# A change to a kernel

A Trainium2 kernel in Tile. Each change is traced through the code before it is run; then its result is given, and at the end why.

## The inputs

From the reference program:

~~~python
D_MODEL = 1024
BATCH = 1
SEQ = 1024
DEPTH = 1
DEC_BATCH = 1
DEC_SEQ = 64
PAST_LEN = 512
CHUNK = 64
EPS = 1e-6
D_PLE = 256
D_FF = 3072
FFN_CONV = 3
D_LRU = 512
LRU_HEADS = 8
LRU_HEAD_DIM = D_LRU // LRU_HEADS
LRU_CONV = 4
LRU_C = 8.0
GLA_HEADS = 4
GLA_DK = 64
GLA_DV = 128
GLA_KEY = GLA_HEADS * GLA_DK
GLA_VAL = GLA_HEADS * GLA_DV
GLA_RANK = 16
GLA_TAU = 16.0
SSD_HEADS = 8
SSD_HEAD_DIM = 64
SSD_INNER = SSD_HEADS * SSD_HEAD_DIM
SSD_GROUPS = 2
SSD_STATE = 128
SSD_CONV = 4
SSD_XBC = SSD_INNER + 2 * SSD_GROUPS * SSD_STATE
D_MIX = D_LRU + GLA_VAL + SSD_INNER
IN_WIDTHS = (D_LRU, D_LRU, GLA_KEY, GLA_KEY, GLA_VAL, GLA_VAL, GLA_RANK, SSD_INNER, SSD_XBC, SSD_HEADS)
D_IN = D_LRU * 2 + GLA_KEY * 2 + GLA_VAL * 2 + GLA_RANK + SSD_INNER + SSD_XBC + SSD_HEADS
kernel_name = "hybrid_streaming_encoder_step"
_first_inputs = setup_inputs
_narrow_inputs = setup_inputs
~~~

The reference program's inputs, by name, type and shape:

~~~text
x_prompt: float32 [1, 1024, 1024]
x_sample: float32 [1, 64, 1024]
state_lru_conv: float32 [1, 1, 3, 512]
state_lru_h: float32 [1, 1, 512]
state_gla: float32 [1, 1, 4, 64, 128]
state_ssd_conv: float32 [1, 1, 3, 1024]
state_ssd: float32 [1, 1, 8, 64, 128]
state_ffn_conv: float32 [1, 1, 2, 3072]
p_prompt: float32 [1, 1, 1024, 256]
p_sample: float32 [1, 1, 64, 256]
norm_mix: float32 [1, 1024]
w_in: float32 [1, 1024, 4120]
lru_conv_w: float32 [1, 4, 512]
lru_conv_b: float32 [1, 512]
lru_w_r: float32 [1, 8, 64, 64]
lru_b_r: float32 [1, 512]
lru_w_i: float32 [1, 8, 64, 64]
lru_b_i: float32 [1, 512]
lru_lambda: float32 [1, 512]
gla_w_lr: float32 [1, 16, 256]
gla_b_lr: float32 [1, 256]
gla_norm: float32 [1, 512]
ssd_conv_w: float32 [1, 4, 1024]
ssd_conv_b: float32 [1, 1024]
ssd_dt_bias: float32 [1, 8]
ssd_a_log: float32 [1, 8]
ssd_d: float32 [1, 8]
ssd_norm: float32 [1, 512]
w_out: float32 [1, 1536, 1024]
norm_ffn: float32 [1, 1024]
ffn_w_gate: float32 [1, 1024, 3072]
ffn_w_up: float32 [1, 1024, 3072]
ffn_conv_w: float32 [1, 3, 3072]
ffn_conv_b: float32 [1, 3072]
ffn_w_down: float32 [1, 3072, 1024]
norm_ple: float32 [1, 1024]
ple_w_gate: float32 [1, 1024, 1024]
ple_w_proj: float32 [1, 256, 1024]
norm_final: float32 [1024]
~~~

## The kernel

This version passes the check below. Parts that the changes do not touch are left out, as marked.

~~~python
import itertools
from contextlib import ExitStack
import concourse.bass as bass
import concourse.tile as tile
from concourse import mybir
from concourse.masks import make_identity
from concourse._compat import with_exitstack
F32 = mybir.dt.float32
F32R = mybir.dt.float32r
I32 = mybir.dt.int32
AF = mybir.ActivationFunctionType
OP = mybir.AluOpType
AX = mybir.AxisListType
PSUM = bass.MemoryType.PSUM
DRAM = bass.MemoryType.DRAM
D = 1024
KD = 8
EPS = 1e-6
CH = [(0, 384), (384, 384), (768, 320)]
NC = len(CH)
TOK = 1088
SEGS = [[(0, 384)], [(0, 384)], [(0, 256), (256, 64)]]
BLK = [(b // 3, (b % 3) * 128, 128) for b in range(8)] + [(2, 256, 64)]
FF = 3072
GF = 4
HF = 544
HI = 272
NP = 9
GP = 3
def f32(ap):
    return ap.bitcast(F32)
@with_exitstack
def trunk(ctx: ExitStack, tc: tile.TileContext, I, O):
    nc = tc.nc
    V, A, G, PE, SY = nc.vector, nc.scalar, nc.gpsimd, nc.tensor, nc.sync
    const = ctx.enter_context(tc.tile_pool(name="const", bufs=1))
    wpool = ctx.enter_context(tc.tile_pool(name="wpool", bufs=3))
    qst, xst, pst = ExitStack(), ExitStack(), ExitStack()
    xnq = qst.enter_context(tc.tile_pool(name="xnq", bufs=1))
    xnp = xst.enter_context(tc.tile_pool(name="xnp", bufs=1))
    mmp = pst.enter_context(tc.tile_pool(name="mmp", bufs=3, space=PSUM))
    smp = pst.enter_context(tc.tile_pool(name="smp", bufs=4, space=PSUM))
    smps = [smp]
    post = ExitStack()
    pop = post.enter_context(tc.tile_pool(name="pop", bufs=1, space=PSUM))
    mmps = [mmp]
    dram = ctx.enter_context(tc.tile_pool(name="dram", bufs=1, space=DRAM))
    mmn = itertools.count()
    def mm_tile():
        pool = mmps[next(mmn) % len(mmps)]
        return pool.tile([128, 512], F32, tag="mm", name="mm")
    def sm_tile():
        return smps[0].tile([128, 512], F32, tag="sm", name="sm")
    A.preload_act_table_set("sqrt_and_others")
    ident = const.tile([128, 128], F32, name="ident")
    make_identity(nc, ident)
    ones = const.tile([128, 128], F32, name="ones")
    G.memset(ones, 1.0)
    cmst = ExitStack()
    cm = cmst.enter_context(tc.tile_pool(name="cm", bufs=1, side="right"))
    tri = cm.tile([128, 128], F32, name="tri")
    G.affine_select(out=tri, in_=ones, pattern=[[1, 128]], compare_op=OP.is_ge, fill=0.0, base=0,
                    channel_multiplier=-1)
    cmask = cm.tile([128, 2, 64], I32, name="cmask")
# ... lines 65 to 67 left out
    eps = const.tile([128, 1], F32, name="eps")
    G.memset(eps, EPS)
    one = const.tile([128, 1], F32, name="one")
    G.memset(one, 1.0)
    par = {}
    def load_pack(i, pack, pool=const):
        n = sum(m for _, m in pack)
        rows = pool.tile([128, 128], F32, tag="rows", name="rows", bufs=1)
        cols = const.tile([128, n], F32, name=f"cols{i}")
# ... lines 77 to 83 left out
        ps = sm_tile()
        PE.transpose(ps[:, :n], rows[:n, :], ident[:n, :n])
        V.tensor_copy(cols, ps[:, :n])
    def start(gen):
        next(gen)
        return gen
    def end(gen):
        for _ in gen:
            pass
    wslots = {"pools": [wpool], "n": 0}
    def unit_load(ap):
        kt, cols = ap.shape[0] // 128, ap.shape[1]
        raw = wpool.tile([128, kt, cols], F32, tag="wr", name="wr", bufs=2)
        SY.dma_start(raw, ap.rearrange("(k p) n -> p k n", p=128))
        return raw
    def unit_split(raw):
        pool = wslots["pools"][wslots["n"] % len(wslots["pools"])]
        wslots["n"] += 1
        hi = pool.tile(list(raw.shape), F32R, tag="wh", name="wh")
        lo = pool.tile(list(raw.shape), F32R, tag="wl", name="wl")
        split(hi, lo, raw)
        return hi, lo
    def unit(ap):
        return unit_split(unit_load(ap))
    lanes = []
    def lane(gen):
        lanes.append([gen, 0])
        return gen
    def tick():
        for e in list(lanes):
            if e[1] > 0:
                e[1] -= 1
            else:
                try:
                    e[1] = next(e[0]) - 1
                except StopIteration:
                    lanes.remove(e)
    def finish(*gens):
        while any(not gens or e[0] in gens for e in lanes):
            tick()
    def mm3(out, terms):
        n = 3 * len(terms)
        every = 8 if n % 8 == 0 else 6
        k = 0
        for wh, wl, xh, xl in terms:
            for w, x in ((wh, xh), (wh, xl), (wl, xh)):
                PE.matmul(out, w, x, start=(k == 0), stop=(k == n - 1))
                k += 1
                if k % every == 0:
                    tick()
    def act_tiles(c):
        w = CH[c][1]
        h = xnp.tile([128, 4, w], F32R, tag=f"h{c}", name=f"h{c}")
        l = xnp.tile([128, 4, w], F32R, tag=f"l{c}", name=f"l{c}")
        return h, l
    def act_rows():
        hl = [xnq.tile([128, 4, TOK], F32R, tag=n, name=n) for n in ("qh", "ql")]
        return [tuple(t[:, :, t0:t0 + w] for t in hl) for t0, w in CH]
    def split(h, l, x):
        A.activation(h, x, AF.Copy)
        V.tensor_sub(l, x, f32(h))
    def feat_terms(u, xs, m, nk, k0=0):
        hi, lo = u
        r = []
        for k in range(nk):
            h, l = xs[(k0 + k) // 4]
            r.append((hi[:, k, m * 128:(m + 1) * 128], lo[:, k, m * 128:(m + 1) * 128],
                      h[:, (k0 + k) % 4, :], l[:, (k0 + k) % 4, :]))
        return r
    def sumsq(pool, c, tot, k, x, scratch=None):
        w = CH[c][1]
        if k == 0:
            if pool is not None:
                tot = pool.tile([128, w], F32, tag=f"nr_t{c}", name="nr_t")
            A.activation(tot, x, AF.Square)
        else:
            sq = sm_tile()[:, :w] if scratch is None else scratch
            A.activation(sq, x, AF.Square)
            V.tensor_add(tot, tot, sq)
        return tot
    def rstd(c, tot, dim):
        w = CH[c][1]
        ps = sm_tile()
        PE.matmul(ps[:, :w], ones, tot, start=True, stop=True)
        A.activation(tot, ps[:, :w], AF.Sqrt, bias=eps, scale=1.0 / dim)
        V.reciprocal(tot, tot)
        return tot
    xsp = [dram.tile([128, KD, w], F32, name=f"xsp{c}") for c, (t0, w) in enumerate(CH)]
    def tokens(name, b):
        lead = "a b t d -> (a b t) d" if name == "p" else "b t d -> (b t) d"
        if b < 8:
            return I[name + "_prompt"].rearrange(lead)[b * 128:(b + 1) * 128, :]
        return I[name + "_sample"].rearrange(lead)
    xn = [list(p) for p in zip([act_tiles(c) for c in range(NC)], act_rows())]
    ypool, p0st = ExitStack(), ExitStack()
    yq = ypool.enter_context(tc.tile_pool(name="yq", bufs=1))
    p0 = p0st.enter_context(tc.tile_pool(name="ph0", bufs=2))
    end(load_pack(0, [("norm_mix", 8)], p0))
    xts = {}
    def xload(b):
        L = BLK[b][2]
        xts[b] = p0.tile([128, D], F32, tag="xt", name="xt", bufs=4)
        SY.dma_start(xts[b][:L, :], tokens("x", b))
    def xblock(b):
        c, off, L = BLK[b]
        sl = slice(off, off + L)
        xt = xts.pop(b)
        x = p0.tile([128, KD, 128], F32, tag="x", name="x", bufs=3)
        sq = x.rearrange("p k t -> p (k t)")
        ss = p0.tile([128, 1], F32, tag="ss", name="ss")
        if b in (0, 2):
            V.scalar_tensor_tensor(sq[:L], xt[:L], 1.0, xt[:L], op0=OP.mult, op1=OP.mult, accum_out=ss[:L])
        else:
            A.activation(sq[:L], xt[:L], AF.Square, accum_out=ss[:L])
        A.activation(ss[:L], ss[:L], AF.Sqrt, bias=eps[:L], scale=1.0 / D)
        V.reciprocal(ss[:L], ss[:L])
        yield 1
# ... lines 201 to 203 left out
        for q in range(2):
            ps = mm_tile() if c == 0 and q else sm_tile()
            for k in range(4):
                PE.transpose(ps[:, k * 128:k * 128 + L], xt[:L, (4 * q + k) * 128:(4 * q + k + 1) * 128],
# ... lines 208 to 210 left out
        rb = p0.tile([128, 128], F32, tag="rb", name="rb")
        A.activation(rb[:, :L], pr[:, :L], AF.Copy)
        for q, ps in enumerate(pss):
            t = p0.tile([128, 4, 128], F32, tag="xg", name="xg", bufs=4)
# ... lines 215 to 220 left out
        for q, ps in enumerate(pss):
            A.activation(x[:, 4 * q:4 * q + 4, :L], ps.rearrange("p (k t) -> p k t", k=4)[:, :, :L], AF.Copy)
        A.dma_start(xsp[c][:, :, sl], x[:, :, :L])
    def xchunk(c):
        bs = [b for b in range(9) if BLK[b][0] == c]
        for b in bs:
            yield from xblock(b)
            if b + 3 in range(6, 9):
                xload(b + 3)
            yield 1
    W = I["w_in"][0]
# ... lines 232 to 235 left out
    outp = yq.tile([128, 80], F32, name="outp")
    qk = [yq.tile([128, 4, w], F32, name=f"qk{c}") for c, (t0, w) in enumerate(CH)]
    lr = yq.tile([80, 384], F32, name="lr")
    dtm = yq.tile([128, 9, 8], F32, name="dtm")
    G.memset(dtm, 0.0)
    swst = ExitStack()
    sw = swst.enter_context(tc.tile_pool(name="sw", bufs=1))
    smw = sw.tile([128, KD, 40], F32, name="smw")
    smh = sw.tile([128, KD, 104], F32R, name="smh")
# ... lines 245 to 252 left out
    def proj(u, c):
        ps = mm_tile()
        mm3(ps[:, :CH[c][1]], feat_terms(u, xn[c], 0, KD))
        return ps
    def qk_in(i, u=None):
        if u is None:
            u = unit(W[:, 1024 + 128 * i:1152 + 128 * i])
        for c in range(NC):
            A.activation(qk[c][:, i, :], proj(u, c)[:, :CH[c][1]], AF.Copy)
            yield c
    def lrdt_in():
        for c, (t0, w) in enumerate(CH):
# ... lines 265 to 271 left out
            dr = sw.tile([40, w], F32, tag="dr", name="dr", bufs=2)
            A.activation(dr, ps[:40, :w], AF.Copy)
            V.tensor_add(lr[32 * c:32 * c + 16, :w], dr[:16, :], ps[64:80, :w])
            V.tensor_add(dr[32:40, :], dr[32:40, :], ps[96:104, :w])
            lane(dt_turn(c, dr))
            yield c
    def dt_turn(c, dr):
        yield 3
        for b in range(9):
            bc, off, L = BLK[b]
            if bc == c:
                ps = sm_tile()
                PE.transpose(ps[:L, :8], dr[32:40, off:off + L], ident[32:40, 32:40])
                V.tensor_copy(dtm[:L, b, :], ps[:L, :8])
    def xchunks():
        for c in (1, 2):
            xl = lane(xchunk(c))
            yield c
            finish(xl)
        yield NC
    def run(*units):
        for _ in zip(*units):
            pass
# ... lines 295 to 300 left out
    def softplus(x, u, z, s):
        A.activation(u, x, AF.Abs)
        A.activation(u, u, AF.Exp, scale=-1.0)
        V.tensor_scalar(z, u, 2.0, None, op0=OP.add)
        V.reciprocal(z, z)
# ... lines 306 to 312 left out
        V.tensor_scalar(x, x, 0.0, None, op0=OP.max)
        V.scalar_tensor_tensor(x, s, 2.0, x, op0=OP.mult, op1=OP.add)
    scw = const.tile([128, 32], F32, name="scw")
    scb = const.tile([128, 8], F32, name="scb")
    gnh, brh, bih, c4, c4m, *spl = [const.tile([128, 4], F32, name=n) for n in (
        "gnh", "brh", "bih", "c4", "c4m", "spl_u", "spl_z", "spl_s")]
    def parameters():
        yield 12
        end(pack1)
        for t, nm in ((scw, "ssd_conv_w"), (scb, "ssd_conv_b"), (gnh, "gla_norm"), (brh, "lru_b_r"), (bih, "lru_b_i")):
            V.tensor_scalar(t, par[nm], 0.5, None, op0=OP.mult)
        yield 1
        V.tensor_scalar(c4, par["lru_lambda"], -1.0, None, op0=OP.mult)
        softplus(c4, *spl)
        V.tensor_scalar(c4, c4, 2.0, None, op0=OP.mult)
        V.tensor_scalar(c4m, c4, -2.0, None, op0=OP.mult)
# ... lines 329 to 334 left out
    mx = mixst.enter_context(tc.tile_pool(name="mx", bufs=1, side="right", reuse_waits="tile"))
    ysp = [dram.tile([128, 4, w], F32, name=f"ysp{c}") for c, (t0, w) in enumerate(CH)]
    lst = ExitStack()
    lp = lst.enter_context(tc.tile_pool(name="lp", bufs=1, side="right", reuse_waits="tile"))
    hsp = [dram.tile([128, 4, w], F32, name=f"hsp{c}") for c, (t0, w) in enumerate(CH)]
    bd = {}
    for nm in ("lru_w_r", "lru_w_i"):
        t = lp.tile([128, 4, 128], F32, name=nm + "_bd")
# ... lines 343 to 347 left out
    def padded(pool, tag, c, width, ps, prev, state, bufs):
        w = CH[c][1]
        pd = width - 1
        raw = pool.tile([128, w + 2 * pd], F32, tag=tag, name=tag, bufs=bufs)
        if c == 0:
            G.memset(raw[:, 0:pd], 0.0)
        else:
            G.tensor_copy(raw[:, 0:pd], prev)
        starts = []
        o = 0
        for i, (s, n) in enumerate(SEGS[c]):
            if i:
                G.tensor_copy(raw[:, o:o + pd], state)
            A.activation(raw[:, o + pd:o + pd + n], ps[:, s:s + n], AF.Copy)
            starts.append(o)
            o += pd + n
        return raw, starts
    def conv(out, raw, starts, c, width, wcol, bias):
        for (s, n), o in zip(SEGS[c], starts):
            A.activation(out[:, s:s + n], raw[:, o:o + n], AF.Identity, bias=bias, scale=wcol(0))
            for j in range(1, width):
                V.scalar_tensor_tensor(out[:, s:s + n], raw[:, o + j:o + j + n], wcol(j), out[:, s:s + n],
                                       op0=OP.mult, op1=OP.add)
    def tails(raw, starts, c, pd, dst_p, dst_s):
        if c == NC - 1:
            for (s, n), o, dst in zip(SEGS[c], starts, (dst_p, dst_s)):
                G.tensor_copy(dst, raw[:, o + n:o + n + pd])
    hprev = {}
    def lru(t):
        u = unit(W[:, 128 * t:128 * t + 128])
        prev = None
        for c, (t0, w) in enumerate(CH):
            ps = proj(u, c)
            raw, st = padded(lp, "lraw", c, 4, ps, prev, par["state_lru_conv"][:, t::4], 2)
            prev = raw[:, 384:387] if c < 2 else None
            tails(raw, st, c, 3, outp[:, t:t + 9:4], outp[:, 12 + t:12 + t + 9:4])
            xc = lp.tile([128, w], F32, tag="l_xc", name="l_xc", bufs=3)
# ... lines 385 to 388 left out
    def lru_rest(t, c, xc):
# ... lines 390 to 396 left out
        s = lp.tile([128, w], F32, tag="l_s", name="l_s", bufs=2)
        ig = lp.tile([128, w], F32, tag="l_i", name="l_i", bufs=2)
        rc = lp.tile([128, w], F32, tag="l_r", name="l_r", bufs=2)
        a = lp.tile([128, w], F32, tag="l_a", name="l_a", bufs=2)
        A.activation(s, pr[:, :w], AF.Tanh, bias=brh[:, t:t + 1], scale=0.5)
        A.activation(ig, pi[:, :w], AF.Tanh, bias=bih[:, t:t + 1], scale=0.5)
        A.activation(rc, s, AF.Exp, bias=c4m[:, t:t + 1], scale=c4m[:, t:t + 1])
        A.activation(s, s, AF.Tanh, bias=c4[:, t:t + 1], scale=c4[:, t:t + 1])
        yield 2
        V.scalar_tensor_tensor(ig, ig, 1.0, xc, op0=OP.add, op1=OP.mult)
        V.scalar_tensor_tensor(a, rc, 1.0, s, op0=OP.add, op1=OP.mult)
        V.tensor_scalar(a, a, -1.0, 1.0, op0=OP.mult, op1=OP.add)
        A.activation(s, s, AF.Sqrt)
        yield 1
        V.scalar_tensor_tensor(rc, rc, 1.0, s, op0=OP.add, op1=OP.mult)
        V.scalar_tensor_tensor(ig, ig, 0.5, rc, op0=OP.mult, op1=OP.mult)
        hh = lp.tile([128, w], F32, tag="l_h", name="l_h", bufs=3)
        for i, (o, n) in enumerate(SEGS[c]):
            init = par["state_lru_h"][:, t:t + 1] if i else (0.0 if c == 0 else hprev[t])
            V.tensor_tensor_scan(hh[:, o:o + n], a[:, o:o + n], ig[:, o:o + n], init, op0=OP.mult, op1=OP.add)
        hprev[t] = hh[:, 383:384] if c < 2 else None
        if c == NC - 1:
            G.tensor_copy(outp[:, 24 + t:25 + t], hh[:, 255:256])
            G.tensor_copy(outp[:, 28 + t:29 + t], hh[:, 319:320])
        SY.dma_start(hsp[c][:, t, :], hh)
    def ssd_tiles(tag):
        return [mx.tile([128, 2, w], F32, tag=f"{tag}{c}", name=f"{tag}{c}") for c, (t0, w) in enumerate(CH)]
    def ssd_in(ti, dst, m):
        u = unit(W[:, 3088 + 128 * ti:3216 + 128 * ti])
        prev = None
        for c, (t0, w) in enumerate(CH):
            ps = proj(u, c)
            raw, st = padded(mx, "raw", c, 4, ps, prev, par["state_ssd_conv"][:, ti::8], 2)
            if c < NC - 1:
                prev = mx.tile([128, 3], F32, tag="halo", name="halo", bufs=4)
# ... lines 432 to 435 left out
            th = mx.tile([128, w], F32, tag="th", name="th")
# ... lines 437 to 439 left out
    def ssd_group(g, xs, bc):
        S = None
        hs = slice(4 * g, 4 * g + 4)
        def decays(b):
            cb = ms.tile([128, 4, 128], F32, tag="s_cb", name="s_cb", bufs=2)
            SY.dma_start(cb, bass.AP(tensor=cumd.tensor, offset=cumd.offset + (b * 8 + 4 * g) * 128,
                                     ap=[[0, 128], [128, 4], [1, 128]]))
            return cb
        nextcb = decays(0)
        yield 3
        for b, (c, off, L) in enumerate(BLK):
            sl = slice(off, off + L)
            X = xs[c]
            cb = nextcb
            if b == 8:
# ... lines 455 to 457 left out
                S = ms.tile([128, 4, 64], F32, tag="s_S", name="s_S", bufs=2)
# ... lines 459 to 465 left out
            dc = ms.tile([128, 4, 128], F32, tag="s_dc", name="s_dc")
# ... lines 467 to 470 left out
            xd = ms.tile([128, 4, 64], F32, tag="s_xd", name="s_xd")
            V.tensor_mul(xd[:L], ps[:L, :256].rearrange("p (h e) -> p h e", h=4),
                         dtm[:L, b, hs, None].to_broadcast([L, 4, 64]))
            bt = ms.tile([128, 128], F32, tag="s_bt", name="s_bt")
            if S is not None:
                A.activation(cb[:, :, :L], cb[:, :, :L], AF.Exp)
            A.activation(bt[:L], ps[:L, 256:384], AF.Copy)
            A.activation(dc[:L, :, :L], dc[:L, :, :L], AF.Exp)
            xw = ms.tile([128, 4, 64], F32, tag="s_xw", name="s_xw")
# ... lines 480 to 495 left out
            if b == 7:
                s0 = ms.tile([128, 2, 128], F32, tag="s_s0", name="s_s0")
# ... lines 498 to 500 left out
            Sn = ms.tile([128, 4, 64], F32, tag="s_S", name="s_S", bufs=2)
            if S is None:
                V.tensor_copy(Sn, pd3)
            else:
                V.tensor_mul(Sn, S, elast[:, b, hs, None].to_broadcast([128, 4, 64]))
                V.tensor_add(Sn, Sn, pd3)
            S = Sn
# ... lines 508 to 513 left out
            if b >= 7:
# ... lines 515 to 518 left out
                so = ms.tile([128, 2, 128], F32, tag="s_xw", name="s_so")
                A.activation(so.rearrange("p t s -> p (t s)"), ps[:, :256], AF.Copy)
                dst = O["p_ssd" if b == 7 else "s_ssd"][0, 0, 4 * g:4 * g + 4].rearrange(
                    "(t h) p s -> (h p) t s", t=2)
                SY.dma_start(dst, so)
    wlr = cm.tile([80, 256], F32, name="wlr")
    for c in range(NC):
        SY.dma_start(wlr[32 * c:32 * c + 16, :], I["gla_w_lr"][0])
    pack2 = start(load_pack(2, [("norm_ffn", 8), ("norm_ple", 8), ("ffn_conv_b", 24), ("state_ffn_conv", 48)]))
# ... lines 528 to 536 left out
    sd = sdst.enter_context(tc.tile_pool(name="sd", bufs=1, reuse_waits="tile"))
    dcol = const.tile([128, 4], F32, name="dcol")
# ... lines 539 to 542 left out
    dtb = sd.tile([128, 8], F32, name="dtb")
    nea = sd.tile([128, 8], F32, name="nea")
# ... lines 545 to 550 left out
    softplus(dtm, *[sd.tile([128, 9, 8], F32, name=f"spd{i}") for i in range(3)])
    dA = mx.tile([128, 9, 8], F32, name="dA")
    V.tensor_mul(dA, dtm, rb(nea))
    G.memset(dA[64:128, 8, :], 0.0)
    cum = mx.tile([128, 9, 8], F32, name="cum")
    wend = mx.tile([128, 9, 8], F32, name="wend")
    elast = mx.tile([128, 9, 8], F32, name="elast")
    ps = sm_tile()
    PE.matmul(ps[:, :72], tri, dA.rearrange("p b h -> p (b h)"), start=True, stop=True)
    V.tensor_copy(cum.rearrange("p b h -> p (b h)"), ps[:, :72])
    ps = sm_tile()
# ... lines 562 to 565 left out
    ps = sm_tile()
    PE.transpose(ps[:72, :128], cum.rearrange("p b h -> p (b h)"), ident)
    cumT = sd.tile([72, 128], F32, name="cumT")
    V.tensor_copy(cumT, ps[:72, :128])
    cumd = dram.tile([72, 128], F32, name="cumd")
# ... lines 571 to 580 left out
    yp = ypool.enter_context(tc.tile_pool(name="yp", bufs=1, reuse_waits="tile"))
    msst = ExitStack()
    ms = msst.enter_context(tc.tile_pool(name="ms", bufs=1, reuse_waits="tile"))
# ... lines 584 to 586 left out
    vp = vst.enter_context(tc.tile_pool(name="vp", bufs=1, reuse_waits="tile"))
    vb = [vp.tile([128, 512], F32, name=f"vb{b}") for b in range(9)]
    def values():
        for hf in range(2):
            us = [unit(W[512 * q:512 * q + 512, 1536 + 256 * hf:1792 + 256 * hf]) for q in range(2)]
            for b, (c, off, L) in enumerate(BLK):
                ps = mm_tile()
                terms = []
                for k in range(KD):
                    h, l = xn[c][k // 4]
                    u = us[k // 4]
                    terms.append((h[:, k % 4, off:off + L], l[:, k % 4, off:off + L], u[0][:, k % 4, :],
                                  u[1][:, k % 4, :]))
                mm3(ps[:L, :256], terms)
                A.activation(vb[b][:L, 256 * hf:256 * hf + 256], ps[:L, :256], AF.Copy)
    gst = ExitStack()
    gp = gst.enter_context(tc.tile_pool(name="gp", bufs=1, side="right", reuse_waits="tile"))
    NS = 2
    Sg = []
    for i in range(NS):
        t = gp.tile([128, 2, 2, 128], F32, name=f"Sg{i}")
# ... lines 608 to 610 left out
    for i in range(2):
        t = gp.tile([128, 4, 128], F32, name=f"gsT{i}")
        G.memset(t, 0.0)
        sT.append(t)
    dec = [gp.tile([128, 2, 6], F32, name=f"dec{c}") for c in range(NC)]
    ki = {}
    def gla_gate(c):
        t0, w = CH[c]
        n = w // 64
        ki[c] = gp.tile([128, 2, w], F32, tag="ki", name=f"ki{c}", bufs=2)
        for t in range(2):
            ps = sm_tile()
            r = slice(32 * c, 32 * c + 16)
            PE.matmul(ps[:, :w], wlr[r, t * 128:(t + 1) * 128], lr[r, :w], start=True, stop=True)
            yield 1
            b = par["gla_b_lr"][:, t:t + 1]
            e = gp.tile([128, w], F32, tag="g_e", name="g_e")
            a = gp.tile([128, w], F32, tag="g_a", name="g_a")
            cu = gp.tile([128, w], F32, tag="g_c", name="g_c")
            tc.keep_in_program_order(A.preload_act_table_set("natural_log_exp_and_others"))
            A.activation(e, ps[:, :w], AF.Abs, bias=b)
            V.tensor_scalar(a, ps[:, :w], b, 0.0, op0=OP.add, op1=OP.min)
            A.activation(e, e, AF.Exp, scale=-1.0)
            A.activation(e, e, AF.Ln, bias=one)
            yield 1
            V.tensor_sub(a, a, e)
# ... lines 637 to 641 left out
            yield 1
            A.activation(e, cu, AF.Exp, scale=1.0 / 16)
            V.scalar_tensor_tensor(qk[c][:, t, :], qk[c][:, t, :], 0.125, e, op0=OP.mult, op1=OP.mult)
            G.tensor_copy(dec[c][:, t, :n], e3[:, :, 63])
            V.tensor_sub(a3, c3[:, :, 63:64].to_broadcast([128, n, 64]), c3)
            A.activation(a, a, AF.Exp, scale=1.0 / 16)
            A.activation(cu, cu, AF.Exp, scale=-1.0 / 16)
            yield 1
            V.tensor_mul(ki[c][:, t, :], qk[c][:, 2 + t, :], cu)
            V.tensor_mul(qk[c][:, 2 + t, :], qk[c][:, 2 + t, :], a)
    gstate = {"i": 0, "first": True}
    def gla_block(b):
        c, off, L = BLK[b]
        ncc = L // 64
        if b == 8:
# ... lines 657 to 662 left out
        Q, KK, v = qk[c], ki[c], vb[b]
        sl = slice(off, off + L)
        ps = sm_tile()
        for t in range(2):
# ... lines 667 to 670 left out
        for s in range(2):
            ps = sm_tile()
            pss.append(ps)
            for t in range(2):
                for cc in range(ncc):
                    o = off + 64 * cc
                    PE.matmul(ps[64 * cc:64 * cc + 64, t * 64:t * 64 + 64], KK[64 * s:64 * s + 64, t, o:o + 64],
                              Q[64 * s:64 * s + 64, t, o:o + 64], start=True, stop=True)
        yield 1
        ke = gp.tile([128, 256], F32, tag="g_ke", name="g_ke", bufs=2)
        A.activation(ke[:L, :], pk[:L, :256], AF.Copy)
        for s, ps in enumerate(pss):
            for cc in range(ncc):
                r = slice(64 * cc, 64 * cc + 64)
                V.copy_predicated(st[r, s::2, r], cmask[r], ps[r, :128].rearrange("p (t i) -> p t i", t=2))
        yield 1
        po = pop.tile([128, 512], F32, tag="po", name="po")
# ... lines 688 to 690 left out
        for cc in range(ncc):
            S = Sg[gstate["i"]]
            r = slice(64 * cc, 64 * cc + 64)
            if not gstate["first"]:
                for t in range(2):
                    PE.matmul(po[r, t * 256:(t + 1) * 256], Q[:, t, off + 64 * cc:off + 64 * cc + 64],
                              S[:, t].rearrange("p s e -> p (s e)"), start=False, stop=True,
                              skip_group_check=True)
# ... lines 699 to 706 left out
            Sn = Sg[i]
            g = (off + 64 * cc) // 64
            for s in range(2):
                q = slice(64 * s, 64 * s + 64)
                if gstate["first"]:
                    V.tensor_copy(Sn[q, :, s, :], pd[q, :256].rearrange("p (t e) -> p t e", t=2))
                else:
                    for t in range(2):
                        V.scalar_tensor_tensor(Sn[q, t, s, :], S[q, t, s, :], dec[c][q, t, g:g + 1],
# ... lines 716 to 719 left out
        if b >= 7:
            dst = O["p_gla" if b == 7 else "s_gla"][0, 0]
            S = Sg[gstate["i"]]
            for s in range(2):
                SY.dma_start(dst[s::2].rearrange("h k e -> k h e"), S[64 * s:64 * s + 64, :, s, :])
        outs.append(lane(gla_out(Q, sl, L, po)))
    def gla_out(Q, sl, L, po):
        on = gp.tile([128, 4, 128], F32, tag="g_on", name="g_on", bufs=2)
        p3 = po.rearrange("p (h e) -> p h e", h=4)
        A.activation(on[:L], p3[:L], AF.Square)
        ss = gp.tile([128, 4], F32, tag="g_ss", name="g_ss", bufs=2)
        V.reduce_sum(ss[:L], on[:L], axis=AX.X)
        yield 1
        A.activation(ss[:L], ss[:L], AF.Sqrt, bias=eps[:L], scale=1.0 / 128)
        V.reciprocal(ss[:L], ss[:L])
        V.tensor_mul(on[:L], p3[:L], ss[:L, :, None].to_broadcast([L, 4, 128]))
# ... lines 736 to 739 left out
        yield 1
        A.activation(Q[:, :, sl], pt.rearrange("p (h e) -> p h e", h=4)[:, :, :L], AF.Copy)
    gated, done, outs = [], [], []
    def gla_gates():
        for c in range(NC):
            while c == 2 and 0 not in done:
                yield 1
            yield from gla_gate(c)
            yield 1
            gated.append(c)
    def gla():
        for c in range(NC):
            while not vready or c not in gated:
                yield 1
            for b in range(9):
                if BLK[b][0] == c:
                    yield from gla_block(b)
            done.append(c)
    def gate(col, apply, after=None):
        for t in range(4):
            u = unit(W[:, col + 128 * t:col + 128 * t + 128])
            for c in range(NC):
                apply(proj(u, c), c, t)
                if after is not None:
                    after(c, t)
    def gate_b(ps, c, t):
        w = CH[c][1]
        th = yp.tile([128, w], F32, tag="gth", name="gth", bufs=2)
        A.activation(th, ps[:, :w], AF.Tanh, scale=0.5)
        V.scalar_tensor_tensor(th, th, 1.0, ps[:, :w], op0=OP.add, op1=OP.mult)
        V.scalar_tensor_tensor(qk[c][:, t, :], qk[c][:, t, :], gnh[:, t:t + 1], th, op0=OP.mult, op1=OP.mult)
    yad = [dram.tile([128, 4, w], F32, name=f"yad{c}") for c, (t0, w) in enumerate(CH)]
    def gate_a(ps, c, t):
        w = CH[c][1]
        th = yp.tile([128, w], F32, tag="gth", name="gth", bufs=2)
        y = yp.tile([128, w], F32, tag="gy", name="gy", bufs=2)
        SY.dma_start(y, hsp[c][:, t, :])
        A.activation(th, ps[:, :w], AF.Gelu_apprx_tanh)
        V.tensor_mul(y, y, th)
        SY.dma_start(yad[c][:, t, :], y)
    def gate_c(ps, c, t):
        w = CH[c][1]
        th = yp.tile([128, w], F32, tag="gth", name="gth", bufs=2)
        y = yc[c][:, t, :]
        SY.dma_start(y, ysp[c][:, t, :])
        A.activation(th, ps[:, :w], AF.Tanh, scale=0.5)
        V.scalar_tensor_tensor(th, th, 1.0, ps[:, :w], op0=OP.add, op1=OP.mult)
        V.scalar_tensor_tensor(y, y, 0.5, th, op0=OP.mult, op1=OP.mult)
        xtot[c] = sumsq(nrm, c, xtot[c], t, y,
                        yp.tile([128, w], F32, tag="gy", name="gy", bufs=2) if t else None)
    def flush_outp():
        ps = sm_tile()
        PE.transpose(ps[:80, :128], outp, ident)
        ot = yq.tile([80, 128], F32, name="outpT")
        V.tensor_copy(ot, ps[:80, :128])
        r = 0
        for nm, n in (("p_lru_conv", 12), ("s_lru_conv", 12), ("p_lru_h", 4), ("s_lru_h", 4),
                      ("p_ssd_conv", 24), ("s_ssd_conv", 24)):
            dst = O[nm]
            SY.dma_start(bass.AP(tensor=dst.tensor, offset=dst.offset, ap=[[128, n], [1, 128]]), ot[r:r + n, :])
            r += n
# ... lines 801 to 819 left out
    mmps[:] = [mmp, mmp, mmp, pst.enter_context(tc.tile_pool(name="mmx", bufs=1, space=PSUM))]
# ... lines 821 to 827 left out
    xp = xst2.enter_context(tc.tile_pool(name="xp", bufs=1, side="right", reuse_waits="tile"))
    nrm = xst2.enter_context(tc.tile_pool(name="nrm", bufs=1, side="right", reuse_waits="tile"))
    ost = ExitStack()
    op = ost.enter_context(tc.tile_pool(name="op", bufs=1, side="right", reuse_waits="tile"))
    xtot = [None] * NC
    yc = [op.tile([128, 4, w], F32, name=f"yc{c}") for c, (t0, w) in enumerate(CH)]
    XK = [xp.tile([128, 4, TOK], F32, name=f"X{i}") for i in range(2)]
    xspill = dram.tile([128, KD, TOK], F32, name="xspill")
    hidd = dram.tile([128, FF // 128 - 2 * NP, TOK], F32, name="hidd")
    hq = {n: dram.tile([128, NP, HF], F32, name="hq_" + n) for n in ("b11", "t2", "t1", "b21", "t3", "b22", "t4")}
    ppd = dram.tile([128, KD, TOK], F32, name="ppd")
    WO = I["w_out"][0]
    bq = act_rows()
    ys = {"a": [], "b": bq, "c": []}
    def xv(c, m):
        t0, w = CH[c]
        return XK[m // 4][:, m % 4, t0:t0 + w]
    def to_parts(key, c, x):
        if key == "b":
            h, l = bq[c]
        else:
            h, l = act_tiles(c)
            ys[key].append((h, l))
        split(h, l, x)
    def between(c, t):
        t0, w = CH[c]
        if t == 1:
            for i in range(2):
                SY.dma_start(XK[i][:, :, t0:t0 + w], xsp[c][:, 4 * i:4 * i + 4, :])
        if t == 3:
            y = op.tile([128, 4, CH[c][1]], F32, tag="ya", name="ya")
            SY.dma_start(y, yad[c])
            to_parts("a", c, y)
            to_parts("b", c, qk[c])
    gate(2576, gate_c, between)
    def norm_c():
        for c in range(NC):
            tot = rstd(c, xtot[c], 512)
            yield 2
            for k in range(4):
                V.scalar_tensor_tensor(yc[c][:, k, :], yc[c][:, k, :], par["ssd_norm"][:, k:k + 1], tot,
                                       op0=OP.mult, op1=OP.mult)
                yield 1
    def acc(c, m, ps, last):
        w = CH[c][1]
        V.tensor_add(xv(c, m), xv(c, m), ps[:, :w])
        if last:
            xtot[c] = sumsq(nrm, c, xtot[c], m, xv(c, m))
            last(c, m)
    def add_proj(rows, ins, k, after=None, last=None):
        cols = 1024 // k
        nm = cols // 128
        nu = D // cols
        def one(u, c, q):
            for m in range(nm):
                ps = mm_tile()
                mm3(ps[:, :CH[c][1]], feat_terms(u, [ins[c]], m, k))
                acc(c, nm * q + m, ps, last)
        if after:
            us = [unit(rows[:, cols * q:cols * q + cols]) for q in range(nu)]
            for c in range(NC):
                for q in range(nu):
                    one(us[q], c, q)
                after(c)
        else:
            for q in range(nu):
                u = unit(rows[:, cols * q:cols * q + cols])
                for c in range(NC):
                    one(u, c, q)
    nc_lane = lane(norm_c())
    add_proj(WO[0:512], ys["a"], 4)
    finish(nc_lane)
    for c in range(NC):
        to_parts("c", c, yc[c])
    add_proj(WO[512:1024], ys["b"], 4)
# ... lines 903 to 905 left out
    ept = est.enter_context(tc.tile_pool(name="ept", bufs=1, reuse_waits="tile"))
    wx = est.enter_context(tc.tile_pool(name="wx", bufs=3, reuse_waits="tile"))
    pTt = [ept.tile([128, 2, TOK], F32R, name=n) for n in ("pTh", "pTl")]
    def embedding():
        pt8 = ept.tile([128, 8, 256], F32, name="pt8")
        pt1 = ept.tile([64, 256], F32, name="pt1")
# ... lines 912 to 914 left out
        yield 12
        for b, (c, off, L) in enumerate(BLK):
            pt = pt8[:, b, :] if b < 8 else pt1
            t0 = CH[c][0] + off
            ps = sm_tile()
            for k in range(2):
# ... lines 921 to 926 left out
    def norm_rows(c):
# ... lines 928 to 934 left out
        if c == 1:
            h, l = [xnq.tile([128, KD, HF], F32R, tag=n, name=n) for n in ("qh", "ql")]
# ... lines 937 to 940 left out
    def spill(c, m):
        t0, w = CH[c]
        if m % 2:
            SY.dma_start(xspill[:, m - 1:m + 1, t0:t0 + w], XK[m // 4][:, m % 4 - 1:m % 4 + 1, t0:t0 + w])
# ... lines 945 to 950 left out
    for q in range(2):
        u = unit(I["ple_w_proj"][0][:, 512 * q:512 * q + 512])
        for m in range(4):
            for c, (t0, w) in enumerate(CH):
                ps = mm_tile()
                mm3(ps[:, :w], feat_terms(u, [tuple(t[:, :, t0:t0 + w] for t in pTt)], m, 2))
                po = ept.tile([128, w], F32, tag="po", name="po", bufs=4)
                A.activation(po, ps[:, :w], AF.Copy)
                SY.dma_start(ppd[:, 4 * q + m, t0:t0 + w], po)
    finish()
# ... lines 961 to 964 left out
    rp1 = rst.enter_context(tc.tile_pool(name="rp1", bufs=1, reuse_waits="tile"))
    def half(name, pool):
        return tuple(pool.tile([128, 4, HF], F32R, name=name + n) for n in "hl")
    t1, t2 = [half(n, rp1) for n in ("t1", "t2")]
    rp2 = rst.enter_context(tc.tile_pool(name="rp2", bufs=1, reuse_waits="tile"))
    t3, b22, t4 = [half(n, rp2) for n in ("t3", "b22", "t4")]
    w2 = rst.enter_context(tc.tile_pool(name="w2", bufs=1, reuse_waits="tile"))
    WG, WU, WD = I["ffn_w_gate"][0], I["ffn_w_up"][0], I["ffn_w_down"][0]
    wslots["pools"] = [wpool]
    def quad_weights(ap, pool, cut):
# ... lines 975 to 978 left out
        s12 = pool.tile([128, 2 * n, 128], F32, tag="s12", name="s12")
# ... lines 980 to 982 left out
        be = unit_split(s12)
        s34 = pool.tile([128, 2 * n, 128], F32, tag="s34", name="s34")
# ... lines 985 to 988 left out
        de = tuple(pool.tile([128, n, 128], F32R, tag=t, name=t) for t in ("dh", "dl"))
# ... lines 990 to 993 left out
    def halves(t, i):
        return t[:, 4 * i:4 * i + 4, :]
    first = quad_weights(WG[:, 0:256], w2, halves)
    for a, n in ((0, 224), (224, 320)):
        s = slice(a, a + n)
        x11, x12 = XK[0][:, :, a:a + n], XK[0][:, :, HF + a:HF + a + n]
        x21, x22 = XK[1][:, :, a:a + n], XK[1][:, :, HF + a:HF + a + n]
# ... lines 1001 to 1010 left out
    qp = qpst.enter_context(tc.tile_pool(name="qp", bufs=1, space=PSUM, reuse_waits="tile"))
    smps[0] = qpst.enter_context(tc.tile_pool(name="smq", bufs=2, space=PSUM, reuse_waits="tile"))
    def prod(ps, w, x, new):
        for i in range(2):
            n, kt = 0, w[0].shape[1]
            for k in range(kt):
                for wt, xt in ((w[0], x[0]), (w[0], x[1]), (w[1], x[0])):
                    PE.matmul(ps[:, i, :HI], wt[:, k, :], xt[:, k, HI * i:HI * i + HI], start=new and n == 0,
                              stop=n == 3 * kt - 1, skip_group_check=True)
                    n += 1
    def quad_psum():
        t = [qp.tile([128, 2, 512], F32, tag=n, name=n) for n in ("qa", "qb", "qd")]
        return t + [x[:, :, :HI] for x in t]
    def by_halves(*ts):
        return [t.rearrange("p (i n) -> p i n", i=2) for t in ts]
    def quad(w, take11, places):
        A_, B_, D_, pa, pb, pd = quad_psum()
        o11, = by_halves(w2.tile([128, HF], F32, tag="o11", name="o11"))
        prod(A_, w["a11"], xq["b11"], True)
        A.activation(o11, pa, AF.Copy)
        yield
        o12, o21, o22 = by_halves(*places())
# ... lines 1033 to 1044 left out
    def to_g11(ps):
        A.activation(by_halves(raws[0][:, 2:2 + HF])[0], ps, AF.Copy)
    def gate_places():
        return raws[0][:, 2 + HF:], raws[1][:, 2:2 + HF], raws[1][:, 2 + HF:]
    first = start(quad(first, to_g11, gate_places))
    for a, n in ((0, 224), (224, 320)):
        s = slice(a, a + n)
        split(b22[0][:, :, s], b22[1][:, :, s], XK[1][:, :, HF + a:HF + a + n])
        split(t4[0][:, :, s], t4[1][:, :, s], XK[1][:, :, a:a + n])
    xst2.close()
    fop = ctx.enter_context(tc.tile_pool(name="fop", bufs=1, side="right", reuse_waits="tile"))
    frp = ctx.enter_context(tc.tile_pool(name="frp", bufs=2, side="right", reuse_waits="tile"))
    stp = ctx.enter_context(tc.tile_pool(name="stp", bufs=2, side="right", reuse_waits="tile"))
    fp = fst.enter_context(tc.tile_pool(name="fp", bufs=1, side="right", reuse_waits="tile"))
    fouts = fop.tile([128, 96], F32, name="fouts")
    def conv_rows(j, raw):
        wcol = lambda q: par["ffn_conv_w"][:, q * 24 + j:q * 24 + j + 1]
        bias = par["ffn_conv_b"][:, j:j + 1]
        G.tensor_copy(fouts[:, j:j + 25:24], raw[:, 1024:1026])
        G.tensor_copy(fouts[:, 48 + j:48 + j + 25:24], raw[:, TOK:TOK + 2])
        t = fp.tile([128, TOK], F32, tag="ft", name="ft", bufs=2)
        A.activation(t, raw[:, 0:TOK], AF.Identity, bias=bias, scale=wcol(0))
        for q in (1, 2):
            V.scalar_tensor_tensor(t, raw[:, q:q + TOK], wcol(q), t, op0=OP.mult, op1=OP.add)
        sx = fp.tile([128, 4], F32, tag="sx", name="sx", bufs=2)
        G.tensor_copy(sx[:, 0:2], par["state_ffn_conv"][:, j::24])
        G.tensor_copy(sx[:, 2:4], raw[:, 1026:1028])
        e = t[:, 1024:1026]
        V.tensor_scalar(e, sx[:, 0:2], wcol(0), bias, op0=OP.mult, op1=OP.add)
        for q in (1, 2):
            V.scalar_tensor_tensor(e, sx[:, q:q + 2], wcol(q), e, op0=OP.mult, op1=OP.add)
        A.activation(t, t, AF.Gelu_apprx_tanh)
        return t
    Lh, Rh = slice(0, HF), slice(HF, TOK)
    for p in range(FF // 256):
        cols = slice(256 * p, 256 * p + 256)
        raws = []
        for i in range(2):
            r = frp.tile([128, 2 + TOK], F32, tag="fraw", name="fraw")
            G.memset(r[:, 0:2], 0.0)
            raws.append(r)
        end(quad(quad_weights(WG[:, cols], w2, halves), to_g11, gate_places) if p else first)
        ts = [conv_rows(2 * p + i, raws[i]) for i in range(2)]
        u0 = fp.tile([128, HF], F32, tag="u0", name="u0")
        u1 = fp.tile([128, TOK], F32, tag="u1", name="u1")
        def to_u11(ps):
            t = ts[0][:, Lh].rearrange("p (i n) -> p i n", i=2)
            V.tensor_mul(t, t, ps)
# ... lines 1093 to 1107 left out
    ps = sm_tile()
    PE.transpose(ps[:96, :128], fouts, ident)
    fo = fp.tile([96, 128], F32, name="foutsT")
# ... lines 1111 to 1117 left out
    xp = ctx.enter_context(tc.tile_pool(name="xq", bufs=1, side="right", reuse_waits="tile"))
    XM = [xp.tile([128, TOK], F32, name=f"Xm{m}") for m in range(KD)]
    def x_load(q):
        for m in (2 * q, 2 * q + 1):
            SY.dma_start(XM[m], xspill[:, m, :])
    def xv(c, m):
        t0, w = CH[c]
        return XM[m][:, t0:t0 + w]
    dst_ = ExitStack()
    w3 = dst_.enter_context(tc.tile_pool(name="w3", bufs=1, reuse_waits="tile"))
    dp = dst_.enter_context(tc.tile_pool(name="dp", bufs=1, reuse_waits="tile"))
    Z = []
    for i in range(2):
        t = frp.tile([128, 2 + TOK], F32, tag="fraw", name="Z")
        Z += [t[:, Lh], t[:, Rh]]
    def inner(n):
        return tuple(dp.tile([128, GP, HF], F32R, tag=n + i, name=n + i) for i in "hl")
    def down_weights(g, q):
        return quad_weights(WD[256 * GP * g:256 * GP * (g + 1), 256 * q:256 * q + 256], w3, lambda t, i: t[:, i::2, :])
    for g in range(NP // GP):
        w = down_weights(g, 0)
        hs = {n: inner(n) for n in ("t1", "b21", "b11", "t2", "t3", "b22", "t4")}
        for n, src in hq.items():
            st = stp.tile([128, GP, HF], F32, tag="st", name="st")
            SY.dma_start(st, src[:, GP * g:GP * g + GP, :])
            split(hs[n][0], hs[n][1], st)
            if g == 0 and n == "t2":
                x_load(0)
        for q in range(4):
            if q:
                w = down_weights(g, q)
            if g == 0 and q < 3:
                x_load(q + 1)
            A_, B_, D_, pa, pb, pd = quad_psum()
# ... lines 1152 to 1154 left out
            if g:
                V.tensor_add(z, z, pa)
            else:
                A.activation(z, pa, AF.Copy)
            prod(B_, w["s2"], hs["t2"], True)
            V.tensor_add(c12, c12, pb)
# ... lines 1161 to 1175 left out
    xnp = ctx.enter_context(tc.tile_pool(name="xnd", bufs=2, reuse_waits="tile"))
    wx = ctx.enter_context(tc.tile_pool(name="wy", bufs=1, reuse_waits="tile"))
    nrm = ctx.enter_context(tc.tile_pool(name="nrq", bufs=1, side="right", reuse_waits="tile"))
    mmps[:] = [ctx.enter_context(tc.tile_pool(name="mmd", bufs=4, space=PSUM, reuse_waits="tile"))]
    smps[0] = ctx.enter_context(tc.tile_pool(name="smd", bufs=4, space=PSUM, reuse_waits="tile"))
    wslots["pools"], wslots["n"] = [wpool, wpool, wpool, wx], 0
    def act_tiles(c):
        w = CH[c][1]
        return tuple(xnp.tile([128, 4, w], F32R, tag=f"{n}{c}", name=f"d{n}{c}") for n in "hl")
    xn[:] = [[], [], []]
    def x_parts(c, m):
        if m % 4 == 0:
            xn[c].append(act_tiles(c))
        h, l = xn[c][-1]
        split(h[:, m % 4, :], l[:, m % 4, :], xv(c, m))
    def scale(c):
        yield 3
        rstd(c, xtot[c], D)
    normed = [None] * NC
    def before_ple(c):
        normed[c] = lane(scale(c))
    for k0, k in ((2 * NP, 2), (2 * NP + 2, 4)):
        ins = []
        for c, (t0, w) in enumerate(CH):
            st = stp.tile([128, k, w], F32, tag="st", name="st")
            SY.dma_start(st, hidd[:, k0 - 2 * NP:k0 - 2 * NP + k, t0:t0 + w])
            h, l = act_tiles(c)
            split(h[:, :k, :], l[:, :k, :], st)
            ins.append((h, l))
        last = k == 4
        add_proj(WD[k0 * 128:(k0 + k) * 128], ins, k, before_ple if last else None, x_parts if last else None)
    WP = I["ple_w_gate"][0]
    us = {}
    def ple_unit(m):
        wslots["pools"] = [wpool]
        raw = unit_load(WP[:, 128 * m:128 * m + 128])
        V.tensor_mul(raw, raw, par["norm_ple"][:, :, None].to_broadcast([128, KD, 128]))
        us[m] = unit_split(raw)
    ple_unit(0)
    ple_unit(1)
    ep = ctx.enter_context(tc.tile_pool(name="ep", bufs=1, reuse_waits="tile"))
    gfin = ep.tile([128, D], F32, name="gfin")
    src = I["norm_final"]
    SY.dma_start(gfin, bass.AP(tensor=src.tensor, offset=src.offset, ap=[[0, 128], [1, D]]))
    yo, fs = {}, {}
    def to_tokens(b, q):
        c, off, L = BLK[b]
        gain = gfin[:L, 512 * q:512 * q + 512]
        if q == 0:
            fs[b] = ep.tile([128, 2], F32, tag="fs", name="fs", bufs=5)
        y = ep.tile([128, 512], F32, tag="yo", name="yo", bufs=8)
        ps = sm_tile()
        for k in range(4):
            PE.transpose(ps[:L, k * 128:(k + 1) * 128], xv(c, 4 * q + k)[:, off:off + L], ident)
        A.activation(y[:L, :], ps[:L, :], AF.Square, accum_out=fs[b][:L, q:q + 1])
        if q == 0:
            V.tensor_mul(y[:L, :], ps[:L, :], gain)
            yo[b] = y
            return
        r = fs[b][:L, 0:1]
        V.tensor_add(r, r, fs[b][:L, 1:2])
        A.activation(r, r, AF.Sqrt, bias=eps[:L], scale=1.0 / D)
        V.reciprocal(r, r)
        y0 = yo.pop(b)
        A.activation(y0[:L, :], y0[:L, :], AF.Copy, scale=r)
        V.scalar_tensor_tensor(y[:L, :], ps[:L, :], r, gain, op0=OP.mult, op1=OP.mult)
        dst = O["y_prompt"][0, b * 128:(b + 1) * 128, :] if b < 8 else O["y_sample"][0]
        for h, t in enumerate((y0, y)):
            SY.dma_start(dst[:, 512 * h:512 * h + 512], t[:L, :])
    order = [(m, c) for c in range(NC) for m in (0, 1)] + [(m, c) for m in range(2, 6) for c in range(NC)]
    order += [(m, c) for c in range(NC) for m in (6, 7)]
    for n, (m, c) in enumerate(order):
        t0, w = CH[c]
        if m not in us:
            ple_unit(m)
            if m == 6:
                ple_unit(7)
        if m == 0:
            finish(normed[c])
        pp = ep.tile([128, w], F32, tag="pp", name="pp", bufs=3)
        SY.dma_start(pp, ppd[:, m, t0:t0 + w])
        ps = proj(us[m], c)
        sg = ep.tile([128, w], F32, tag="sg", name="sg", bufs=2)
        V.tensor_mul(sg, ps[:, :w], xtot[c])
        A.activation(sg, sg, AF.Sigmoid)
        V.tensor_mul(sg, sg, pp)
        V.tensor_add(xv(c, m), xv(c, m), sg)
        if m == 5 and c == NC - 1:
            for b in range(6, 9):
                to_tokens(b, 0)
        elif m == 7:
            for b in range(9):
                if BLK[b][0] == c:
                    if c < NC - 1:
                        to_tokens(b, 0)
                    to_tokens(b, 1)
_INS = ["x_prompt", "x_sample", "state_lru_conv", "state_lru_h", "state_gla", "state_ssd_conv", "state_ssd",
        "state_ffn_conv", "p_prompt", "p_sample", "norm_mix", "w_in", "lru_conv_w", "lru_conv_b", "lru_w_r", "lru_b_r",
        "lru_w_i", "lru_b_i", "lru_lambda", "gla_w_lr", "gla_b_lr", "gla_norm", "ssd_conv_w", "ssd_conv_b",
        "ssd_dt_bias", "ssd_a_log", "ssd_d", "ssd_norm", "w_out", "norm_ffn", "ffn_w_gate", "ffn_w_up", "ffn_conv_w",
        "ffn_conv_b", "ffn_w_down", "norm_ple", "ple_w_gate", "ple_w_proj", "norm_final"]
_OUTS = [("y_prompt", (1, 1024, 1024)), ("y_sample", (1, 64, 1024)),
         ("p_lru_conv", (1, 1, 3, 512)), ("p_lru_h", (1, 1, 512)), ("p_gla", (1, 1, 4, 64, 128)),
         ("p_ssd_conv", (1, 1, 3, 1024)), ("p_ssd", (1, 1, 8, 64, 128)), ("p_ffn_conv", (1, 1, 2, 3072)),
         ("s_lru_conv", (1, 1, 3, 512)), ("s_lru_h", (1, 1, 512)), ("s_gla", (1, 1, 4, 64, 128)),
         ("s_ssd_conv", (1, 1, 3, 1024)), ("s_ssd", (1, 1, 8, 64, 128)), ("s_ffn_conv", (1, 1, 2, 3072))]
def kernel(**inputs):
    import numpy as _np
    import concourse.bacc as _bacc
    import concourse.tile as _tile
    from concourse import mybir as _mybir
    from concourse.bass_utils import run_bass_kernel_spmd as _run
    nc = _bacc.Bacc("TRN2", target_bir_lowering=False, num_devices=1)
    arrays, ins, outs = {}, {}, {}
    for name in _INS:
        a = _np.ascontiguousarray(inputs[name])
        arrays[f"in_{name}_dram"] = a
        ins[name] = nc.dram_tensor(f"in_{name}_dram", a.shape, _mybir.dt.from_np(a.dtype), kind="ExternalInput").ap()
    for name, shape in _OUTS:
        dt = _mybir.dt.from_np(_np.dtype("float32"))
        outs[name] = nc.dram_tensor(f"out_{name}_dram", shape, dt, kind="ExternalOutput").ap()
    with _tile.TileContext(nc) as tc:
        trunk(tc, ins, outs)
    r = _run(nc, [arrays], core_ids=[0])
    return tuple(r.results[0][f"out_{name}_dram"] for name, _ in _OUTS)
~~~

## The check

Each version is built for the chip and then run in the instruction-level simulator with its race detector on. The run must end, and the outputs must be finite and agree with the reference within bounds. A version can fail by a data race, a semaphore race, a deadlock, NaN or inf, wrong values, a read of memory that it has not written, or a refusal by the build. The simulator fills memory that was never written with NaN and refuses most reads of bytes that still belong to an earlier tile. Tile gives a tile its slot at its first write; tiles of one tag take their slots in the order in which the code first writes them, while other ready work may be reordered; a deadlock over slots is found when the kernel is built.

## Change 1, to the kernel above

~~~diff
--- before.py
+++ after.py
@@ -1218,27 +1218,36 @@
     src = I["norm_final"]
     SY.dma_start(gfin, bass.AP(tensor=src.tensor, offset=src.offset, ap=[[0, 128], [1, D]]))
     yo, fs = {}, {}
+    half2 = {}
     def to_tokens(b, q):
         c, off, L = BLK[b]
-        gain = gfin[:L, 512 * q:512 * q + 512]
-        if q == 0:
-            fs[b] = ep.tile([128, 2], F32, tag="fs", name="fs", bufs=5)
+        n = b % 3
+        if n == 0 and q == 0:
+            fs[c] = ep.tile([128, 2, 3], F32, tag="fs", name="fs", bufs=2)
+            if c == NC - 1:
+                G.memset(fs[c], 0.0)
         y = ep.tile([128, 512], F32, tag="yo", name="yo", bufs=8)
         ps = sm_tile()
         for k in range(4):
             PE.transpose(ps[:L, k * 128:(k + 1) * 128], xv(c, 4 * q + k)[:, off:off + L], ident)
-        A.activation(y[:L, :], ps[:L, :], AF.Square, accum_out=fs[b][:L, q:q + 1])
+        A.activation(y[:L, :], ps[:L, :], AF.Square, accum_out=fs[c][:L, q, n:n + 1])
         if q == 0:
-            V.tensor_mul(y[:L, :], ps[:L, :], gain)
+            V.tensor_mul(y[:L, :], ps[:L, :], gfin[:L, 0:512])
             yo[b] = y
-            return
-        r = fs[b][:L, 0:1]
-        V.tensor_add(r, r, fs[b][:L, 1:2])
-        A.activation(r, r, AF.Sqrt, bias=eps[:L], scale=1.0 / D)
+        else:
+            half2[b] = y, ps
+    def scales(c, ns):
+        r = fs[c][:, 0, ns]
+        V.tensor_add(r, r, fs[c][:, 1, ns])
+        A.activation(r, r, AF.Sqrt, bias=eps, scale=1.0 / D)
         V.reciprocal(r, r)
+    def put(b):
+        c, off, L = BLK[b]
+        r = fs[c][:L, 0, b % 3:b % 3 + 1]
         y0 = yo.pop(b)
-        A.activation(y0[:L, :], y0[:L, :], AF.Copy, scale=r)
-        V.scalar_tensor_tensor(y[:L, :], ps[:L, :], r, gain, op0=OP.mult, op1=OP.mult)
+        y, ps = half2.pop(b)
+        V.scalar_tensor_tensor(y[:L, :], ps[:L, :], r, gfin[:L, 512:1024], op0=OP.mult, op1=OP.mult)
+        V.tensor_scalar(y0[:L, :], y0[:L, :], r, None, op0=OP.mult)
         dst = O["y_prompt"][0, b * 128:(b + 1) * 128, :] if b < 8 else O["y_sample"][0]
         for h, t in enumerate((y0, y)):
             SY.dma_start(dst[:, 512 * h:512 * h + 512], t[:L, :])
@@ -1257,18 +1266,26 @@
         ps = proj(us[m], c)
         sg = ep.tile([128, w], F32, tag="sg", name="sg", bufs=2)
         V.tensor_mul(sg, ps[:, :w], xtot[c])
-        A.activation(sg, sg, AF.Sigmoid)
+        sig = A.activation(sg, sg, AF.Sigmoid)
         V.tensor_mul(sg, sg, pp)
         V.tensor_add(xv(c, m), xv(c, m), sg)
         if m == 5 and c == NC - 1:
             for b in range(6, 9):
                 to_tokens(b, 0)
+        elif m == 6 and c:
+            with tc.issue_after(sig.ins):
+                scales(c - 1, slice(0, 3))
+            for b in range(3 * c - 3, 3 * c):
+                put(b)
+        elif m == 7 and c < NC - 1:
+            for b in range(3 * c, 3 * c + 3):
+                to_tokens(b, 0)
+                to_tokens(b, 1)
         elif m == 7:
-            for b in range(9):
-                if BLK[b][0] == c:
-                    if c < NC - 1:
-                        to_tokens(b, 0)
-                    to_tokens(b, 1)
+            for b in range(6, 9):
+                to_tokens(b, 1)
+                scales(c, slice(b - 6, b - 5))
+                put(b)
 _INS = ["x_prompt", "x_sample", "state_lru_conv", "state_lru_h", "state_gla", "state_ssd_conv", "state_ssd",
         "state_ffn_conv", "p_prompt", "p_sample", "norm_mix", "w_in", "lru_conv_w", "lru_conv_b", "lru_w_r", "lru_b_r",
         "lru_w_i", "lru_b_i", "lru_lambda", "gla_w_lr", "gla_b_lr", "gla_norm", "ssd_conv_w", "ssd_conv_b",
~~~

### Trace

**1. The diff, hunk by hunk.**
- `half2 = {}` is a new Python dict that holds the second-half `y` and its PSUM tile `ps`.
- `to_tokens`: `fs` becomes one `[128, 2, 3]` tile per chunk `c` (tag "fs", `bufs=2`, previously `[128, 2]` per block with 5). The chunk 2 tile gets `G.memset(fs[c], 0.0)`. The Square's accumulator goes to `fs[c][:L, q, n:n+1]`. For q = 1 the function stops after the Square and stores `half2[b] = y, ps`. Tag "yo" keeps `bufs=8`, and tag "sm" keeps the four banks of `smd`.
- `scales(c, ns)`: add, Sqrt and reciprocal on columns `ns`.
- `put(b)`: scales both halves, with y0 now on VectorE, and stores them.
- Main loop: `sig` names the Sigmoid. At m = 6, c ≥ 1, `scales(c - 1, ...)` and three `put` calls run. At m = 7, c < 2, both halves of three blocks run with no `put`. At m = 7, c = 2, each block gets its second half, its scale and its `put`.

**2. Call order by hand.** `order` ends its middle part with (5, 0), (5, 1), (5, 2), then (6, 0), (7, 0), (6, 1), (7, 1), (6, 2), (7, 2).
- (5, 2): `to_tokens(6,0)`, `(7,0)`, `(8,0)`.
- (6, 0): nothing, since `c` is 0.
- (7, 0): blocks 0, 1, 2, each q = 0 then q = 1.
- (6, 1): `scales(0, 0:3)`, `put(0..2)`.
- (7, 1): blocks 3 to 5; (6, 2): `scales(1)`, `put(3..5)`.
- (7, 2): `to_tokens(b,1)`, `scales`, `put` for b = 6, 7, 8.

Every `put(b)` therefore finds its `yo` and `half2` entries in Python.

**3. Who writes `fs` before it is read?** Chunk 2's tile is allocated at b = 6, q = 0, where `n == 0`, and is cleared first. Block 8 has L = 64, so rows 64 to 127 of its column stay at 0 and Sqrt sees only `eps` there. For chunks 0 and 1 every L is 128, and six accumulators fill both rows of all three columns before `scales(c, slice(0, 3))`. At (7, 2) `slice(b - 6, b - 5)` takes just the column that is complete. No unwritten byte is read.

**4. Do two `fs` slots suffice?** The first writes run in the order chunk 2, chunk 0, chunk 1. Chunk 2 holds its slot to the end. Chunk 0 releases after `put(2)` at (6, 1), before chunk 1's first write at (7, 1). This needs the freed slot to be taken, not a strict rotation. The passing code settles that: with five slots it writes fs for 6, 7, 8, 0, 1, then 2, while 6, 7 and 8 are live until the end. Strict rotation would hand block 2 the slot of block 6. Slots thus come from whatever is free, and two are enough.

**5. Do four `sm` banks suffice now that `ps` stays live?** At (7, 0) the tiles are b0q0, b0q1, b1q0, b1q1, b2q0, b2q1. Each q = 0 tile ends at its Square and `tensor_mul`; each q = 1 tile lives until `put`. Live at the last one: b0q1, b1q1, and b2q1 itself, beside at most b2q0. That is four at most. `proj` at (6, 1) draws from `mmd`, not from `smd`, and the `scale` lanes that call `rstd` were drained by `finish(normed[c])` at m = 0. This suspicion closes on the count.

**6. Do eight `yo` slots suffice?** The line is `y = ep.tile([128, 512], F32, tag="yo", name="yo", bufs=8)`, and its first write is the Square `A.activation(y[:L, :], ...)`. Tiles in first-write order:
- (5, 2): y(6,0), y(7,0), y(8,0): 3 live. Each sits in `yo[b]` and is next read in `put(6..8)` at (7, 2).
- (7, 0): y(0,0) 4, y(0,1) 5, y(1,0) 6, y(1,1) 7, y(2,0) 8, y(2,1) 9.

In the old code block 0's pair was stored and released inside `to_tokens(0, 1)`, so the peak was about five. Here nothing between y(6,0) and y(2,1) has its last access. The ninth tile needs a slot while eight are held.

**7. Can any of the eight be released before the ninth is written?** Take y(0,0). Its last accesses are `V.tensor_scalar(y0[:L, :], y0[:L, :], r, ...)` and its store in `put(0)`. There `r` comes from `scales(0, slice(0, 3))`, whose `V.tensor_add` reads `fs[0][:, 1, 0:3]`. Column 2 of that row is written by the `accum_out` of block 2's q = 1 Square. That same Square is the first write of y(2,1), the tile waiting for a slot. y(0,1), y(1,0), y(1,1) and y(2,0) depend on the same `scales(0)`. A cycle closes among these five.

The other three, y(6,0), y(7,0) and y(8,0), end in `put(6)`, `put(7)` and `put(8)`. `put(6)` reads `half2[6]`, whose y(6,1) is another "yo" tile, first written after y(2,1) in code order. They cannot come free first either.

**8. Could reordering save it?** Other ready work may move, but tiles of one tag are first written in code order, and the edge from the accumulator to `scales(0)` is true data. Delaying y(8,0) would not help, because it precedes y(0,0) in that order. No schedule escapes.

**9. Remaining places.** `tc.issue_after(sig.ins)` puts chunk 0's Sqrt behind chunk 1's Sigmoid on ScalarE; that Sigmoid needs only `proj`, `xtot` and `sg`, so the edge adds no cycle. In `put`, `scalar_tensor_tensor` reads one PSUM tensor, `gfin` from SBUF and a `[L, 1]` scalar, within the limit of one PSUM tensor input that the Trainium skill's PSUM page gives for VectorE. `tensor_scalar` by `r` is a plain SBUF operation. Storage for `fs` does not grow: 2 × 24 bytes against 5 × 8 before padding.

**10. Weighing.** `fs`, PSUM and the operands hold. The "yo" tag needs nine live tiles at (7, 0) and has eight, with the ninth's own Square a precondition for every release. The expected first failure is a slot deadlock, found when the kernel is built, on every schedule.

Verdict before the run: it deadlocks (chance of passing: 3 in 100).

### Result

The version deadlocked.

~~~text
DeadlockException: Deadlock detected!
Tile yo_16674 (needed by I-16680, InstActivation from kernel.py::1233) is waiting for a slot of tag 'yo' (without tag= or offset=, a tile's tag is its name) of pool 'ep' (bufs=8); all of that tag's slots are held by yo_16533, yo_16541, yo_16549, yo_16636, yo_16644, yo_16651, yo_16659, yo_16666.
Tile sm_16770 (needed by I-16771, InstMatmult from kernel.py::1232) is waiting for a slot of tag 'sm' (without tag= or offset=, a tile's tag is its name) of pool 'smd' (bufs=4); all of that tag's slots are held by sm_16645, sm_16660, sm_16675, sm_16762.
If the tiles on a line above must be live at the same time, raise bufs= for their tag or give some of them another tag.
  line 1314, in kernel: with _tile.TileContext(nc) as tc:
~~~

## Trying a fix

Steps 6 and 7 found it: yo_16674 is y(2,1), the ninth live tile against `bufs=8`. The message's second line, sm_16770, follows: sm_16645, sm_16660 and sm_16675 await the blocked `scales(0)`. The repair supplies a ninth slot; the batching stays.

~~~diff
--- before.py
+++ after.py
@@ -1227,5 +1227,5 @@
             if c == NC - 1:
                 G.memset(fs[c], 0.0)
-        y = ep.tile([128, 512], F32, tag="yo", name="yo", bufs=8)
+        y = ep.tile([128, 512], F32, tag="yo", name="yo", bufs=9)
         ps = sm_tile()
         for k in range(4):
~~~

With nine slots the last Square of chunk 0 can write, so `scales(0)` and `put(0)` to `put(2)` free six slots and three banks for chunk 1; chunk 1 again needs three plus six. The bank count of step 5 then holds. The new slot adds 2 KiB per partition. The printed late pools total roughly 200 KB, which likely leaves room below the usable 208 KiB, though left-out lines may hold more. That space is the main risk. Chance of passing: 92 in 100.

The patched version passed the check.

The pass confirms that nine "yo" slots, two fs slots and four banks suffice in the simulator; the patched version was not run on a chip. The patch cures the fault and keeps the batching whole, at the price of 2 KiB per partition. The forecast's space total covered printed pools only; the pass shows that the tiles fit with the left-out lines as well. No other printed tag needs mending.

## Why change 1 failed

Tiles of one tag that are live together need as many slots, and a wait for a slot is safe only if some holder's release does not depend on the waiting write. The rule comes from the check's slot rules and the code. Before the change, `to_tokens(b, 1)` stored and released each block's pair itself, so no pair waited for a later block's Square.

On a chip. The build stops while the instructions are being ordered, so no program exists and nothing reaches a chip.

The trace in hindsight. The verdict before the run was right. Steps 6 and 7 decided it: the ninth tile, and its own Square as a precondition for every release.

Step 9's "Storage for `fs` does not grow: 2 × 24 bytes against 5 × 8 before padding" fails on its own numbers: 48 against 40 bytes, so unpadded it grows by 8. Nothing turns on it.

Step 4's two fs slots and step 5's four banks hold: the patched version keeps both counts and passes.

To carry over. When a change moves a tile's last use out of the function that creates it into a later call, count per tag all tiles live at the latest first write before that call, including those carried over from earlier loop trips. Then, where the count exceeds the slots, check whether every release depends on the waiting write itself or on a later first write of the same tag.
